# A change to a kernel

A Trainium2 kernel in raw Bass. Each change is traced through the code before it is run; then its result is given, and at the end why.

## The inputs

From the reference program:

~~~python
D_MODEL = 1024
BATCH = 1
SEQ = 1024
DEPTH = 2
N_META = 16
HEAD_DIM = 64
N_HEADS = D_MODEL // HEAD_DIM
N_A_LAYERS = DEPTH // 2
N_B_LAYERS = DEPTH - N_A_LAYERS
DECAY_LORA = 64
ICLR_LORA = 64
VRES_LORA = 32
Q_BLOCK = 128
NORM_EPS = 1e-6
GN_EPS = 64e-5
A_IN_WIDTH = 4 * D_MODEL + DECAY_LORA + ICLR_LORA
kernel_name = "yoco_rwkv7_fox_hybrid"
_drawn_inputs = setup_inputs
def setup_inputs(seed: int = 0) -> dict:
    key = jax.random.key(seed)
    ks = iter(jax.random.split(key, 40))
    D, H, NA, NB = D_MODEL, N_HEADS, N_A_LAYERS, N_B_LAYERS
    def nrm(shape, scale):
        return scale * jax.random.normal(next(ks), shape, jnp.float32)
    def unif(shape):
        return jax.random.uniform(next(ks), shape, jnp.float32, 0.05, 0.95)
    return {
        "x": nrm((BATCH, SEQ, D), 1.0),
        "meta_tokens": nrm((N_META, D), 1.0),
        "a_norm": 1.0 + nrm((NA, D), 0.1),
        "a_w_in": nrm((NA, D, A_IN_WIDTH), D ** -0.5),
        "a_shift_mu": unif((NA, A_IN_WIDTH)),
        "a_vres_down": nrm((NA - 1, D, VRES_LORA), D ** -0.5),
        "a_vres_mu": unif((NA - 1, VRES_LORA)),
        "a_vres_up": nrm((NA - 1, VRES_LORA, D), VRES_LORA ** -0.5),
        "a_vres_bias": 0.5 + nrm((NA - 1, D), 0.1),
        "a_decay_up": nrm((NA, DECAY_LORA, D), 0.5 * DECAY_LORA ** -0.5),
        "a_decay_bias": -0.5 + nrm((NA, D), 0.5),
        "a_iclr_up": nrm((NA, ICLR_LORA, D), ICLR_LORA ** -0.5),
        "a_iclr_bias": nrm((NA, D), 0.1),
        "a_k_k": 0.85 + nrm((NA, D), 0.05),
        "a_k_a": 1.0 + nrm((NA, D), 0.05),
        "a_r_k": nrm((NA, D), 0.1),
        "a_gn_w": 1.0 + nrm((NA, D), 0.1),
        "a_gn_b": nrm((NA, D), 0.02),
        "a_w_out": nrm((NA, D, D), 0.5 * D ** -0.5),
        "kv_norm": 1.0 + nrm((D,), 0.1),
        "kv_w": nrm((D, 2 * D + H), D ** -0.5),
        "kv_f_bias": 3.0 + nrm((H,), 0.5),
        "k_norm": 1.0 + nrm((HEAD_DIM,), 0.1),
        "b_norm": 1.0 + nrm((NB, D), 0.1),
        "b_w_in": nrm((NB, D, 2 * D), D ** -0.5),
        "b_q_norm": 1.0 + nrm((NB, HEAD_DIM), 0.1),
        "b_w_out": nrm((NB, D, D), 0.5 * D ** -0.5),
    }
def setup_inputs(seed=0):
    import zlib
    import numpy as np
    out = dict(_drawn_inputs(seed))
    spreads = {}
    factors = {'meta_tokens': 3.75,
     'a_decay_up': 3.6,
     'a_iclr_bias': 5.31,
     'a_k_k': 8.0,
     'a_k_a': 4.152,
     'a_gn_b': 8.0,
     'kv_norm': 4.775,
     'kv_f_bias': 2.835,
     'k_norm': 8.0,
     'b_norm': 4.862,
     'b_q_norm': 7.581}
    for name, (base, spread) in spreads.items():
        noise = np.random.default_rng([zlib.crc32(name.encode()), seed]).standard_normal(out[name].shape)
        drawn = base * np.exp(spread * noise) if base else spread * noise
        out[name] = __import__('jax').numpy.asarray(drawn.astype(out[name].dtype))
    for name, factor in factors.items():
        out[name] = (out[name] * factor).astype(out[name].dtype)
    return out
~~~

## The kernel

This version passes the check below. Parts that the changes do not touch are left out, as marked.

~~~python
from contextlib import ExitStack
import numpy as np
import concourse.bass as bass
from concourse import mybir
F32 = mybir.dt.float32
F32R = mybir.dt.float32r
BF16 = mybir.dt.bfloat16
ALU = mybir.AluOpType
ACT = mybir.ActivationFunctionType
AX = mybir.AxisListType
P = 128
D = 1024
SEQ = 1024
META = 16
T = SEQ + META
HD = 64
H = D // HD
KO = D // P
SEG = 348
TP = 3 * SEG
CH = 64
NT = 9
OFF = NT * P - T
TW = OFF + TP
LORA = 64
A_COLS = 4 * D + 2 * LORA
RMS_EPS = 1e-6
GN_EPS = 64e-5
KK_FLOOR = 1e-12
C_DECAY = float(np.exp(-0.5)) / 2
LN_SCALE = 2.0 ** 20
MASKED = -1e30
SCALE = HD ** -0.5
(Q_MUR, Q_MUK, Q_MUV, Q_MUZ, Q_DB, Q_IB, Q_KK, Q_KA, Q_RK, Q_GW, Q_GB,
 Q_NR, Q_NK, Q_NV, Q_NZ, Q_HDB, Q_HIB, Q_NKA) = range(18)
NQ = 18
ROW_LORA, ROW_AN, ROW_KVN, ROW_BN, ROW_KN, ROW_QN, NROWS = 88, 89, 97, 105, 113, 114, 115
C_LORA = NQ * KO
C_AN, C_KVN, C_BN, C_KN, C_QN, C_NLORA = (C_LORA + 1, C_LORA + 9, C_LORA + 17, C_LORA + 25,
                                          C_LORA + 26, C_LORA + 27)
NCOLS = C_LORA + 28
# ... lines 42 to 56 left out
        self.proj_done = sem("proj_done")
# ... lines 58 to 152 left out
        self.f_logit = sem("f_logit")
# ... lines 154 to 165 left out
        self.b_done = sem("b_done")
        self.b_evac = sem("b_evac")
# ... lines 168 to 177 left out
        self.smax = sem("smax")
        self.mcol_ready = sem("mcol_ready")
        self.m_row_done = sem("m_row_done")
        self.m_row = sem("m_row")
# ... lines 182 to 199 left out
def build(nc, x, meta, rows, w_in, up, w_out, kv_w, f_bias, b_w_in, b_w_out, ident_d, masks_d, levels_d,
          causal_d, out):
    ctx = ExitStack()
    with ctx:
        def sb(name, shape, dt=F32):
            return ctx.enter_context(nc.sbuf_tensor(name, shape, dt))
        S = Signals(lambda name: ctx.enter_context(nc.semaphore(name)))
        X_LOADED = (S.x_loaded0, S.x_loaded1, S.x_loaded2, S.x_loaded3)
        W_LOADED = (S.w_loaded0, S.w_loaded1)
        O_LOADED, FIN_STORED = (S.o_loaded0, S.o_loaded1), (S.fin_stored0, S.fin_stored1)
        XT_LOADED = (S.xt_loaded0, S.xt_loaded1)
        P_DONE, P_MASKED = (S.p_done0, S.p_done1), (S.p_masked0, S.p_masked1)
        X_DONE, X_COPIED = (S.x_done0, S.x_done1), (S.x_copied0, S.x_copied1)
        H_LOADED, C_ROWS = (S.h_loaded0, S.h_loaded1), (S.c_rows0, S.c_rows1)
        xt_scr = nc.dram_tensor("xt_scr", (P, KO * TP), F32, kind="Internal").ap()
        oa_scr = nc.dram_tensor("oa_scr", (KO, P, TP), F32, kind="Internal").ap()
        ob_scr = nc.dram_tensor("ob_scr", (KO, P, SEQ), F32, kind="Internal").ap()
        c_scr = nc.dram_tensor("c_scr", (H, 2, TP), F32, kind="Internal").ap()
# ... lines 218 to 231 left out
        EPS_RMS, EPS_GN, LN_BACK = (cst[:, i:i + 1] for i in range(3))
# ... lines 233 to 238 left out
        ARENA = 24288
        with nc.sbuf_tensor("arena", [P, ARENA], F32) as arena:
# ... lines 241 to 246 left out
        EXTRA = slice(HD, HD + 3)
        ARENA_B = 13848
        arena_b = sb("arena_b", [P, ARENA_B])
        chi, clo = (a[:, 2:4, :, :].rearrange("p s k c -> p (s k c)")[:, 0:TP] for a in (wh, wl))
        ps = ctx.enter_context(nc.psum_tensor("ps", [P, 8, 512], F32))
        at = [0]
        def carve(n):
            at[0] += n
            assert at[0] <= ARENA, at[0]
            return arena[:, at[0] - n:at[0]]
        def carve_b(n):
            at[0] += n
            assert at[0] <= ARENA_B, at[0]
            return arena_b[:, at[0] - n:at[0]]
# ... lines 261 to 269 left out
        SEG_T = [(0, META + 2 * P)] + [(META + i * P, META + (i + 2) * P) for i in (2, 4, 6)]
        NSEG, SW = len(SEG_T), META + 2 * P
# ... lines 272 to 295 left out
        at[0] = 0
        kb, qb, zb, vb, bsq, brs, zg = (carve_b(TP) for _ in range(7))
        vflat = [carve_b(NT * P).rearrange("p (t x) -> p t x", t=NT) for _ in range(2)]
        pt = [carve_b(512) for _ in range(4)]
        ob, den = carve_b(SEQ), carve_b(SEQ)
        mcol = carve_b(KO)
        mpart = carve_b(3 * KO)
# ... lines 303 to 311 left out
        G = [ps[:, 0:3, 0:SEG], ps[:, 3:6, 0:SEG]]
        GO = [ps[:, 1:4, 0:SEG], ps[:, 4:7, 0:SEG]]
        def seg3(a):
            return a.rearrange("p (c t) -> p c t", c=3)
        def param(c, n=1):
            return params[:, c:c + n]
        def q(i):
            return pp[:, i:i + 1]
        def f32(a):
            return a.bitcast(F32)
        TILE_TOK = [META] + [P] * KO
        TILE_AT = [0] + [META + P * i for i in range(KO)]
        STATS = ((0, 4), (4, NT))
        PARTS_X = [(0, 4), (4, 7), (7, NT)]
        PART_T = [(TILE_AT[a], TILE_AT[b - 1] + TILE_TOK[b - 1]) for a, b in PARTS_X]
        N_XN = len(PARTS_X) * KO
        N_XL = N_XN // 2
        tmp_x = [sq2[i // 2][:, (i % 2) * TP // 2:(i % 2 + 1) * TP // 2] for i in range(4)]
        N_A = 1
        N_AO = N_A + 4 * KO
        N_F = N_AO + KO
        N_B = N_F + 1
        N_BO = N_B + 4 * KO
        A_ORDER = [Q_MUK, Q_MUV, Q_MUR, Q_MUZ]
        UNITS = [(qb_, kt) for qb_ in range(2) for kt in range(4 * qb_ + 5)]
        NU = len(UNITS)
        def unit(w):
            qb_, kt = UNITS[w]
            q0 = max(qb_ * 512, kt * P - META)
            n_q = qb_ * 512 + 512 - q0
            off = META + q0 - kt * P
            return min(P, T - kt * P), q0, n_q, off, max(0, min(P - off, n_q))
        KSEG = [(t, i, 512 * i, min(512 * i + 512, META + (t + 1) * P)) for t in range(KO)
                for i in range(-(-(META + (t + 1) * P) // 512))]
        NS = len(KSEG)
        L_VROW1, L_K, L_SK, L_Q, L_SQ, L_V, L_VROW0, L_Z = 0, 2, 5, 8, 11, 14, 17, 19
        NCH = 22
        B_G, B_SM, B_ST, B_PV = (0, 1), (2, 3), (4, 5), (6, 7)
        def chunk(p, local):
            return NCH * p + NCH - 2 + local
        GROUPS = [(0, 1), (2, 3), (4,), (5, 6), (7, 8), (9, 10), (11, 12), (13,)]
        def proj(j, i, *between):
            return [("proj", j, i, 0), *between, ("proj", j, i, 1)]
        def order(e, more):
            maxima = iter([("smax", 1 - e, i) for i in range(NS)])
            def m(n):
                return [next(maxima) for _ in range(n)]
            fill = [[] for _ in GROUPS]
            if e == 0:
                fill[0] = [("vrow", 1, 0), ("vrow", 1, 1), ("stackk", 1), ("stackq", 1)]
                if more:
                    fill[1] = proj(0, 0)
                    fill[2] = m(2) + proj(0, 1, *m(2))
                    fill[3] = m(2) + proj(0, 2, *m(2))
                    fill[4] = ([("sumsq", 0, i) for i in range(3)] + [("den", 1), ("rsq", 0)] + m(1) + proj(1, 0, *m(2)))
                    fill[5] = [("norm", 0)] + m(2) + proj(1, 1, *m(1))
                    fill[6] = [("maxrow", 1)] + proj(1, 2) + [("gated", 1)]
                    fill[7] = [("gate",)]
                else:
                    fill[1] = [("wsplit",)]
                    fill[2] = m(3)
                    fill[3] = m(3) + [("orow", 0)]
                    fill[4] = m(3) + [("den", 1), ("orow", 1)]
                    fill[5] = m(3) + [("gated", 1), ("orow", 2)]
                    fill[6] = m(2) + [("gate",), ("orow", 3)]
                    fill[7] = [("maxrow", 1)]
            elif more:
                fill[0] = [("sumsq", 1, i) for i in range(3)] + [("den", 0), ("rsq", 1)] + proj(2, 0) + [("stackk", 0)]
                fill[1] = proj(2, 1) + [("norm", 1), ("stackq", 0)]
                fill[2] = proj(2, 2) + [("gated", 0)]
                fill[3] = [("vrow", 0, 0), ("vrow", 0, 1)] + m(2) + proj(3, 0, *m(2))
                fill[4] = m(2) + proj(3, 1, *m(2))
                fill[5] = m(2) + [("proj", 3, 2, 0)] + m(2)
                fill[6] = m(2) + [("wsplit",)]
                fill[7] = [("maxrow", 0), ("proj", 3, 2, 1)]
            else:
                for i in range(3):
                    fill[1 + i] = [("orow", 4 + i)]
                fill[2] = [("den", 0), ("gated", 0)] + fill[2]
            steps = [("scores", e, 0)]
            for g in range(len(GROUPS)):
                steps += fill[g]
                if g + 1 < len(GROUPS):
                    steps += [("scores", e, g + 1)]
                steps += [("weighted", e, g)]
            return steps
        def first_round():
            def of(j):
                return sum([proj(j, i) for i in range(3)], [])
            return (of(0) + [("sumsq", 0, i) for i in range(3)] + [("rsq", 0), ("norm", 0), ("forget",)]
                    + of(1) + [("sumsq", 1, i) for i in range(3)] + [("rsq", 1), ("norm", 1)]
                    + [("stackk", 0)] + proj(2, 0) + proj(2, 1) + [("stackq", 0)] + proj(2, 2)
                    + [("vrow", 0, i) for i in range(2)]
                    + [("smax", 0, i) for i in range(5)] + of(3)
                    + [("smax", 0, i) for i in range(5, NS)] + [("maxrow", 0)])
        LEVELS = 6
        B_SY, B_R, B_P, B_M, B_GA = 0, (1, 2), 3, (4, 5), (6, 7)
        XT_, X_ = 0, 1
# ... lines 410 to 412 left out
        S_COLS, Y_AT, META_AT = slice(0, CH), 4 * CH, 6 * CH
        HALVES = (slice(0, CH), slice(CH, P))
        A_BA, A_BR, A_KA, A_KR = (slice(i * CH, (i + 1) * CH) for i in range(4))
        R_A, R_B, R_K, R_V, R_Q = range(5)
        AFTER_A = 3 * 4 * KO
        def head(e):
            return slice(e * HD, (e + 1) * HD)
        def tiles(s_):
            return [(0, 2 * s_ + 1), (1, 2 * s_ + 2)] + ([(2, 0)] if s_ == 0 else [])
        def blocks(s_):
            return [(2 * j + e, j, e) for j, _ in tiles(s_) for e in range(2)]
        def far(x, c):
            return HALVES[c if x == 0 else 1 - c]
        def p_cols(x, n=1):
            return slice(AT_0 + x * CH, AT_0 + (x + n) * CH)
        def xt_cols(nb, x, n=1):
            return slice(AT_0 + (x - nb) * CH, AT_0 + (x - nb + n) * CH)
        def local_cols(u):
            c0 = (u if u < 3 else 2 - u % 2) * P
            return slice(c0, c0 + P)
        def tiles_before(p, s_):
            return NT * p + (2 * s_ + 1 if s_ else 0)
        def unit_back(p, s_, n):
            return (p, s_ - n) if s_ >= n else (p - 1, s_ - n + NSEG)
        def level(p, s_, l):
            return 3 * (NSEG * p + s_) + l % 3
        PARTS = ((0, 3), (3, 6), (6, KO))
        FRONT_IN = [[("decay",), ("k", 0)],
# ... lines 441 to 447 left out
        FRONT_ONLY = ([("low",)] + FRONT_IN[0] + FRONT_IN[1] + [("first", 2, 0), ("first", 2, 1)] + FRONT_IN[2]
                      + [("first", 3, 0), ("first", 3, 1)] + sum(FRONT_IN[3:6], []) + [("rsqrt",)]
                      + sum(FRONT_IN[6:], []))
        EARLY = [[], [("p", 0)], [("x", 0), ("q",)], [("p", 1)], [("x", 1)], [("p", 2)], [("x", 2)], []]
        LATE = [[("p", 3)], [("x", 3)], [("p", 4)], [("x", 4)], [("p", 5)], [("x", 5)], [("wu",)], [("mm",)]]
        BOTH = [[], [("px", 0, 3)], [("px", 4, 0)], [("px", 1, 4)], [("px", 5, 1)], [("px", 2, 5)], [("wx",)], []]
        CHAIN = [[("chain", 1)], [("chain", 2)], [("chain", 3)], [("y",)], [], [], [], []]
# ... lines 455 to 490 left out
        def last_round_order():
            steps, row = [], 0
            for st_ in round_order(NSEG - 1, True, True, True, False, False):
                steps.append(st_)
                if st_[0] in ("x", "wu"):
                    steps.append(("orow", row))
                    row += 1
            return steps
        def tail_order():
            pieces = [("ao", m, k) for k in range(KO - 1) for m in range(2)]
            steps = []
            for st_ in round_order(1, False, False, True, False, False):
                steps.append(st_)
                if st_[0] in ("chain", "y", "gn1"):
                    steps.append(pieces.pop(0))
            return steps + pieces
        block = ctx.enter_context(nc.Block())
        @block.sync
        def _(sp_):
# ... lines 510 to 519 left out
            def load_w(n, src, slot, wait):
                if wait is not None:
                    sync.wait_ge(S.w_lo, wait)
                    if not isinstance(wait, int):
                        sync.sem_inc(S.w_asked, 1)
                sync.dma_start(wr[:, slot, :, 0:src.shape[2]], src).then_inc(W_LOADED[slot], 16)
# ... lines 526 to 567 left out
            def load_h(m):
                if m >= 2:
                    sync.wait_ge(S.fin_sum, m - 1)
                sync.dma_start(hres[m % 2], xt_scr[:, m * TP + META:m * TP + T]).then_inc(H_LOADED[m % 2], 16)
# ... lines 572 to 602 left out
            def scale_w(slot, gain, loaded, width=P):
                pool.wait_ge(W_LOADED[slot], loaded)
                pool.tensor_tensor(wr[:, slot, :, 0:width], wr[:, slot, :, 0:width],
                                   param(gain, KO).unsqueeze(2).to_broadcast([P, KO, width]),
                                   ALU.mult).then_inc(S.w_scaled, 1)
# ... lines 608 to 679 left out
            def scale_b(q_, j):
                scale_w((N_B + j) % 2, (C_KVN, C_BN)[j % 2], 32 * q_ + 16 * ((N_B + j) // 2 + 1))
# ... lines 682 to 700 left out
            def store_ob(p, e):
                pool.wait_ge(S.o_gated, 2 * p + e + 2)
                pool.dma_start(ob_scr[p][head(e), :], ob[head(e), :]).then_inc(S.ob_stored, 16)
                pool.wait_ge(S.ob_stored, 16 * (2 * p + e) + 16)
                pool.sem_inc(S.ob_free, 1)
# ... lines 706 to 723 left out
        def _(act):
            def split_hi(slot, loaded, scaled, hi_free, width=P, slot_hi=None):
                if scaled is None:
                    act.wait_ge(W_LOADED[slot], loaded)
                else:
                    act.wait_ge(S.w_scaled, scaled)
                if hi_free is not None:
                    act.wait_ge(S.proj_done, hi_free + AFTER_A)
                act.activation(wh[:, slot if slot_hi is None else slot_hi, :, 0:width], wr[:, slot, :, 0:width], ACT.Copy).then_inc(S.w_hi, 1)
            def normalise():
                act.wait_ge(S.h_sumsq, len(PARTS_X) + 1)
                act.activation(seg3(rstd), G[0], ACT.Ln, scale=1.0 / D, bias=EPS_RMS).then_inc(S.h_ln, 1)
                act.wait_ge(S.h_ln, 3)
                act.activation(rstd, rstd, ACT.Exp, scale=-0.5).then_inc(S.h_rstd, 1)
                for k in range(KO):
                    act.wait_ge(S.xn_mul, N_XN + k + 1)
                    act.activation(xh[:, k, :], sq2[k % 2], ACT.Copy).then_inc(S.x_hi, 1)
            def split_a(q_, j, half, after):
                act.wait_ge(W_LOADED[(N_A + j) % 2], 32 * q_ + 16 * ((N_A + j) // 2 + 1))
                if after is not None:
                    act.wait_ge(S.proj_done, after)
                k = slice(4 * half, 4 * half + 4)
                act.activation(wh[:, j, k, :], wr[:, (N_A + j) % 2, k, :], ACT.Copy)\
                    .then_inc(S.w_hi if half else S.w_half, 1)
            def load_x(t):
                act.dma_start(xrow[t], x[(t - 1) * P:t * P, :]).then_inc(X_LOADED[t % 4], 16)
# ... lines 750 to 787 left out
            act.wait_ge(S.proj_done, 1)
            act.activation(mut_lo[:, 2 * SEG + 1:], G[0][:, 2, :], ACT.Copy, scale=param(C_LORA)).then_inc(S.mu_done, 1)
            act.wait_ge(S.shifted, 1)
            for t0, t1 in ((0, SEG_T[0][1]), (SEG_T[0][1], TP)):
                act.activation(lo[0:LORA, t0:t1], lo[0:LORA, t0:t1], ACT.Tanh).then_inc(S.lora_tanh, 1)
            def split_row(r, k):
                act.wait_ge(O_LOADED[k % 2], 16 * (KO // 2 * (r // 2) + k // 2 + 1))
                src = osq[k % 2] if r == 1 else obq[k % 2]
                act.activation(xh[:, k, 0:src.shape[1]], src, ACT.Copy).then_inc(S.x_hi, 1)
            def round_act_a(p, s_, steps):
# ... lines 798 to 806 left out
                def mu(j, name):
                    act.wait_ge(S.proj_done, 4 * F + j + 2)
                    if not begin:
                        act.wait_ge(S.shifted, 4 * F - 4 + j + 2)
                        act.wait_ge(S.mu_done, 4 * F - 4 + j + 2)
                    m = n + 2 if s1 else n
                    act.activation(mut[j][:, 1:m], ps[:, B_GA[(0, 1, 0, 0)[j]], 0:m - 1], ACT.Copy, scale=q(name))\
                        .then_inc(S.mu_done, 1)
                def copy_up(pair):
                    src = upall[:, pair * P:(pair + 1) * P] if isinstance(pair, int) else upall[:, bass.ds(pair * P, P)]
                    act.activation(upf, src, ACT.Copy).then_inc(S.up_copied, 1)
                for st_ in steps:
# ... lines 819 to 873 left out
                    elif kind == "rsqrt":
# ... lines 875 to 878 left out
                        if norm:
                            act.wait_ge(S.kk_guard, F + 1)
                            act.activation(bon_s, bon_s, ACT.Ln, scale=LN_SCALE).then_inc(S.kk_ln, 1)
                        if group:
                            act.wait_ge(S.gn_var, n2 + 1)
# ... lines 884 to 970 left out
            def split_b(p, j):
                act.wait_ge(S.w_scaled, 4 * p + 6 + j)
                act.wait_ge(S.b_done, NCH * p + (15, 20, 25, 31)[j])
                act.activation(wh[:, (N_B + j) % 2, :, :], wr[:, (N_B + j) % 2, :, :], ACT.Copy).then_inc(S.w_hi, 1)
            def round_act(p, steps, c_next):
                first = p < 0
                for st_ in steps:
                    kind = st_[0]
# ... lines 979 to 986 left out
                    elif kind == "orow":
                        if st_[1] == 0:
                            act.wait_ge(S.b_done, NCH * KO - 2)
                        split_row(3, st_[1])
                    elif kind == "proj":
                        j, i, half = st_[1:]
                        n_ = chunk(p, (L_K, L_Q, L_V, L_Z)[j] + i)
                        if i == 0 and j < 3 and half == 0:
                            if first and j == 0:
                                split_hi((N_B + 1) % 2, None, 3, N_B)
                            else:
                                split_b(p, j + 1)
                        if half == 0:
                            continue
                        act.wait_ge(S.b_done, n_ + 1)
                        if i == 0 and not first:
                            if j < 2:
                                act.wait_ge(S.stacked, 10 * p + (6, 10)[j])
                            elif j == 3:
                                act.wait_ge(S.bz_gate, p + 1)
                        bank = i if first and j == 0 else B_G[(i + (L_K, L_Q, L_V, L_Z)[j]) % 2]
                        act.activation((kb, qb, vb, zb)[j][:, i * SEG:(i + 1) * SEG], ps[:, bank, 0:SEG],
                                       ACT.Copy).then_inc(S.b_evac, 1)
                        if i == 2 and j < 2:
                            act.wait_ge(S.b_evac, n_ + 1)
                            if j:
                                act.wait_ge(S.b_done, chunk(p, L_SK) + 3)
                            act.activation(bsq, (kb, qb)[j], ACT.Square).then_inc(S.hn_sq, 1)
                    elif kind == "sumsq":
                        j, i = st_[1:]
                        local = (L_SK, L_SQ)[j] + i
                        n_ = chunk(p, local)
                        act.wait_ge(S.b_done, n_ + 1)
                        if i == 0 and not (first and j == 0):
                            act.wait_ge(S.hn_full, 2 * p + 2 + j)
                        act.activation(brs[:, i * SEG:(i + 1) * SEG], ps[:, B_G[local % 2], 0:SEG], ACT.Ln,
                                       scale=1.0 / HD, bias=EPS_RMS).then_inc(S.b_evac, 1)
                    elif kind == "den":
                        n_ = 2 * (p - st_[1]) + st_[1]
                        if n_ >= 0:
                            act.wait_ge(S.pv_read, 2 * n_ + 2)
                            act.activation(den[head(st_[1]), :], den[head(st_[1]), :], ACT.Ln).then_inc(S.d_ln, 1)
                            if ("rsq", 1 - st_[1]) not in steps:
                                act.wait_ge(S.d_ln, n_ + 1)
                                act.activation(den[head(st_[1]), :], den[head(st_[1]), :], ACT.Exp, scale=-1.0)\
                                    .then_inc(S.d_recip, 1)
                    elif kind == "forget":
                        act.wait_ge(S.f_logit, 1)
                        act.activation(f_a[0:H, :], f_in[0:H, :], ACT.Abs).then_inc(S.f_abs, 1)
                        act.wait_ge(S.f_abs, 1)
                        act.activation(f_a[0:H, :], f_a[0:H, :], ACT.Exp, scale=-1.0).then_inc(S.f_abs, 1)
                        act.wait_ge(S.f_abs, 2)
                        act.activation(f_a[0:H, :], f_a[0:H, :], ACT.Ln, bias=1.0).then_inc(S.f_ln, 1)
                        act.wait_ge(S.c_scaled, 1)
                        act.activation(chi[0:H, :], f_b[0:H, :], ACT.Copy).then_inc(S.c_hi, 1)
                    elif kind == "rsq":
                        j = st_[1]
                        act.wait_ge(S.b_evac, chunk(p, (L_SK, L_SQ)[j]) + 3)
                        act.activation(brs, brs, ACT.Exp, scale=-0.5).then_inc(S.hn_rstd, 1)
                        n_ = 2 * p - 1 + j
                        if ("den", 1 - j) in steps and n_ >= 0:
                            act.wait_ge(S.d_ln, n_ + 1)
                            act.activation(den[head(1 - j), :], den[head(1 - j), :], ACT.Exp, scale=-1.0)\
                                .then_inc(S.d_recip, 1)
                    elif kind == "stackk":
                        e = st_[1]
                        q_ = p + 1 - e
                        d = slice(e * HD, (e + 1) * HD)
                        if first:
                            act.wait_ge(S.setup_bp, 8)
                            act.wait_ge(S.c_stored, 32)
# ... lines 1058 to 1060 left out
                    elif kind == "stackq":
# ... lines 1062 to 1065 left out
                        act.activation(qa[e][d, :], qb[d, :], ACT.Copy).then_inc(S.st_hi, 1)
                    elif kind == "vrow":
                        e, i = st_[1:]
                        local = (L_VROW0, L_VROW1)[e] + i
                        act.wait_ge(S.b_done, chunk(p, local) + 1)
                        if p + e > 0:
                            act.wait_ge(S.pv_done, NU * (2 * p + 1 - e))
                        c = slice(e * HD, (e + 1) * HD)
                        bank = ps[:, B_G[local % 2], :]
                        if i == 0:
                            act.activation(vflat[e][:, 0:7, c], bank[:, 0:7 * HD].rearrange("p (t c) -> p t c", c=HD),
                                           ACT.Copy).then_inc(S.b_evac, 1)
                        else:
                            act.activation(vflat[e][:, 7, c], bank[:, 0:HD], ACT.Copy)
                            act.activation(vflat[e][0:META, 8, c], bank[0:META, HD:2 * HD], ACT.Copy)\
                                .then_inc(S.b_evac, 1)
                    elif kind == "gate":
                        act.wait_ge(S.o_gated, 2 * p + 1)
                        act.wait_ge(S.b_evac, chunk(p - 1, L_Z) + 3)
                        act.activation(zg, zb, ACT.Tanh, scale=0.5).then_inc(S.bz_tanh, 1)
                    elif kind == "maxrow":
                        e = st_[1]
                        q_ = p + 1 - e
                        for a in range(2):
                            act.wait_ge(S.m_row_done, 4 * q_ + 2 * e + a + 1)
                            act.activation(qb2[e][HD:HD + 1, META + a * 512:META + (a + 1) * 512], ps[0:1, B_SM[a], :],
                                           ACT.Copy, scale=-1.0).then_inc(S.m_row, 1)
                    elif kind == "scores":
                        e, g = st_[1:]
                        for i, w in enumerate(GROUPS[g]):
                            n_k, q0, n_q, _, _ = unit(w)
                            n_ = NU * (2 * p + e) + w
                            act.wait_ge(S.st_done, n_ + 1)
                            if n_ >= 4:
                                act.wait_ge(S.pv_done, n_ - 3)
                            act.activation(pt[n_ % 4][0:n_k, 0:n_q], ps[0:n_k, B_ST[i], 0:n_q], ACT.Exp,
                                           scale=SCALE).then_inc(S.p_exp, 1)
                    elif kind == "weighted":
# ... lines 1104 to 1106 left out
                        if kt == 4 * qb_ + 4:
# ... lines 1108 to 1112 left out
                            act.wait_ge(S.pv_done, NU * (2 * p + e) + w + 1)
                            act.activation(den[b, c], ps[o, B_PV[qb_], :], ACT.Copy).then_inc(S.pv_read, 1)
            round_act(-1, first_round(), [c_scr[0], None])
            split_b(0, 0)
# ... lines 1117 to 1133 left out
        def _(dve):
            def split_lo(slot, n, width=P, raw=None):
                dve.wait_ge(S.w_hi, n + 1)
                dve.tensor_tensor(wl[:, slot, :, 0:width], wr[:, slot if raw is None else raw, :, 0:width],
                                  f32(wh[:, slot, :, 0:width]), ALU.subtract).then_inc(S.w_lo, 1)
            def normalise():
                dve.wait_ge(S.h_rstd, 3)
                def lo(k):
                    dve.wait_ge(S.x_hi, N_XN + KO + k + 1)
                    dve.tensor_tensor(xl[:, k, :], sq2[k % 2], f32(xh[:, k, :]), ALU.subtract).then_inc(S.x_lo, 1)
                for k in range(KO):
                    if k >= 2:
                        lo(k - 2)
                        dve.wait_ge(S.x_lo, N_XL + KO + k - 1)
                    dve.tensor_tensor(sq2[k % 2], h_t[:, k, :], rstd, ALU.mult).then_inc(S.xn_mul, 1)
                lo(KO - 2)
                lo(KO - 1)
            def row_diag(t):
                n = TILE_TOK[t]
                dve.tensor_scalar(diag[t][0:n, 0:n], ident[0:n, 0:n], row_stat[0:n, t:t + 1], None, ALU.mult)\
                    .then_inc(S.x_diag, 1)
            def x_normed(i):
                c, k = i // KO, i % KO
                t0, t1 = PART_T[c]
                dve.wait_ge(S.h_sumsq, c + 1)
                if i >= 4 and i % 2:
                    dve.wait_ge(S.setup_pool, 6 + (i - 4) // 2 + 1)
                elif i >= 4:
                    dve.wait_ge(S.x_lo, (i - 4) // 2 + 1)
                dve.scalar_tensor_tensor(tmp_x[i % 4][:, 0:t1 - t0], h_t[:, k, t0:t1], param(C_AN + k),
                                         ps[:, 4 + c, 0:t1 - t0], ALU.mult, ALU.mult).then_inc(S.xn_mul, 1)
            def x_low(i):
                (t0, t1), k = PART_T[i // KO], i % KO
                dve.wait_ge(S.x_hi, i + 1)
                dve.tensor_tensor(xl[:, k, t0:t1], tmp_x[i % 4][:, 0:t1 - t0], f32(xh[:, k, t0:t1]), ALU.subtract)\
                    .then_inc(S.x_lo, 1)
# ... lines 1170 to 1240 left out
            def split_lo_a(q_, j, half):
                k = slice(4 * half, 4 * half + 4)
                if half:
                    dve.wait_ge(S.w_hi, 4 * q_ + N_A + j + 1)
                else:
                    dve.wait_ge(S.w_half, 4 * q_ + j + 1)
                lo_ = dve.tensor_tensor(wl[:, j, k, :], wr[:, (N_A + j) % 2, k, :], f32(wh[:, j, k, :]), ALU.subtract)
                if half:
                    lo_.then_inc(S.w_lo, 1)
# ... lines 1250 to 1259 left out
            def split_row(r, k):
                dve.wait_ge(S.x_hi, N_XN + KO * (r - 1) + k + 1)
                src = osq[k % 2] if r == 1 else obq[k % 2]
                dve.tensor_tensor(xl[:, k, 0:src.shape[1]], src, f32(xh[:, k, 0:src.shape[1]]), ALU.subtract)\
                    .then_inc(S.x_lo, 1)
# ... lines 1265 to 1275 left out
                def shift(out_, j, keep):
                    dve.wait_ge(S.mu_done, 4 * F + j + 2)
                    c = slice(2, n + 2) if s1 else slice(0, n)
                    dve.scalar_tensor_tensor(out_, ps[:, B_GA[(0, 1, 0, 0)[j]], c], q(keep), mut[j][:, c],
                                             ALU.mult, ALU.add).then_inc(S.shifted, 1)
                def start_pair():
                    dve.tensor_copy(gp[:, :], pp[:, Q_GW:Q_GW + 2]).then_inc(S.gn_params, 1)
# ... lines 1283 to 1355 left out
                        def mask(lo_, hi_):
                            m = masks[:, lo_:hi_].unsqueeze(1).unsqueeze(1).to_broadcast([P, 2, nj, hi_ - lo_])
                            return dve.tensor_tensor(am[:, :, j0:j0 + nj, lo_:hi_], got[:, :, :, lo_:hi_], m, ALU.mult)
# ... lines 1359 to 1474 left out
            g = G[N_F % 2]
            dve.tensor_scalar(seg3(f_in[0:H, :]), g[0:H], fb_in[0:H, :], None, ALU.add).then_inc(S.f_logit, 1)
            dve.memset(vflat[0][:, :, HD:], 1.0).then_inc(S.setup_b, 1)
            dve.memset(vflat[1][:, :, 0:HD], 1.0).then_inc(S.setup_b, 1)
# ... lines 1479 to 1482 left out
            def round_dve(p, steps):
                for st_ in steps:
# ... lines 1485 to 1496 left out
                    elif kind == "forget":
                        dve.wait_ge(S.f_logit, 1)
                        dve.wait_ge(S.f_abs, 1)
                        dve.tensor_scalar(f_in[0:H, :], f_in[0:H, :], 0.0, None, ALU.min).then_inc(S.f_min, 1)
# ... lines 1501 to 1535 left out
                    elif kind == "smax":
# ... lines 1537 to 1540 left out
                        dve.tensor_reduce(mpart[:, 3 * t + part:3 * t + part + 1], ps[:, B_SM[i % 2], 0:k1 - k0],
                                          AX.X, ALU.max).then_inc(S.smax, 1)
                        if i == NS - 1:
                            dve.wait_ge(S.smax, base + NS)
                            dve.tensor_reduce(mcol, mpart.rearrange("p (t i) -> p t i", i=3), AX.X, ALU.max)\
                                .then_inc(S.mcol_ready, 1)
# ... lines 1547 to 1557 left out
                    elif kind == "gated":
                        b, q_ = head(st_[1]), p - st_[1]
                        n_ = 2 * q_ + st_[1]
                        if n_ >= 0:
                            dve.wait_ge(S.d_recip, n_ + 1)
                            dve.wait_ge(S.pv_free, 2 * n_ + 2)
                            dve.scalar_tensor_tensor(ob[b, :], ob[b, :], 0.5, den[b, :], ALU.mult, ALU.mult)\
                                .then_inc(S.o_scaled, 1)
                            dve.wait_ge(S.o_scaled, n_ + 1)
                            dve.wait_ge(S.bz_gate, q_ + 1)
                            dve.tensor_tensor(ob[b, :], ob[b, :], zg[b, META:T], ALU.mult).then_inc(S.o_gated, 1)
# ... lines 1569 to 1586 left out
        def _(pe):
            def products(group, slot, width=P, segs=3, seg=SEG, channels=range(KO)):
                for c in range(segs):
                    acc = group[0:width, c, 0:seg]
                    t = slice(c * seg, (c + 1) * seg)
                    for k in channels:
                        pe.matmul(acc, wh[:, slot, k, 0:width], xh[:, k, t], start=(k == 0), stop=False)
                        pe.matmul(acc, wl[:, slot, k, 0:width], xh[:, k, t], start=False, stop=False)
                        mm = pe.matmul(acc, wh[:, slot, k, 0:width], xl[:, k, t], start=False, stop=(k == KO - 1))
                return mm
            def over(group, lhs, src):
                for c in range(3):
                    mm = pe.matmul(group[:, c, :], lhs, src[:, c * SEG:(c + 1) * SEG], start=True, stop=True)
                return mm
            pe.wait_ge(S.consts_loaded, 96)
            pe.transpose(ps[:, 7, 0:NROWS], prow[0:NROWS, :], ident[0:NROWS, 0:NROWS]).then_inc(S.param_tr, 1)
            def spread(c):
                a, b = PARTS_X[c]
                pe.wait_ge(S.x_diag, 4 if c == 0 else NT)
                for t in range(a, b):
                    n, t0 = TILE_TOK[t], TILE_AT[t] - TILE_AT[a]
                    mm = pe.matmul(ps[:, 4 + c, t0:t0 + n], all_ones[0:n, :], diag[t][0:n, 0:n], start=True, stop=True,
                                   skip_group_check=True)
                mm.then_inc(S.h_sumsq, 1)
# ... lines 1611 to 1638 left out
            def round_pe_a(p, s_, steps):
# ... lines 1640 to 1651 left out
                p_even, p_odd = (ps[:, b, 0:n + 2 if s1 else n] for b in B_GA)
                def product(j, bank, part):
                    if part == 0:
                        pe.wait_ge(S.w_lo, 4 * q_ + N_A + j + 2)
                    t = slice(t0 - 2 if s1 else t0, t1)
                    for k in range(*PARTS[part]):
                        pe.matmul(bank, wh[:, j, k, :], xh[:, k, t], start=(k == 0), stop=False)
                        pe.matmul(bank, wl[:, j, k, :], xh[:, k, t], start=False, stop=False)
                        mm = pe.matmul(bank, wh[:, j, k, :], xl[:, k, t], start=False, stop=(k == KO - 1))
                    if part == 2:
                        mm.then_inc(S.proj_done, 1)
# ... lines 1663 to 1679 left out
                def x_ready(l):
                    h = l // 3
                    pu, su = (early, late)[h]
                    pe.wait_ge(P_MASKED[h], level(pu, su, l) + 1)
                    if l == 1:
                        pe.wait_ge(X_COPIED[0], level(pu, su, 0) + 1)
                    if l == 3 and has_early:
                        pe.wait_ge(S.ar_masked, 5 * p + s_ + 2)
                    elif l > 3 and has_early:
                        pe.wait_ge(X_COPIED[0], level(*early, l - 4) + 1)
                    elif h == 0 and has_late:
                        pe.wait_ge(X_COPIED[1], level(*late, l) + 1)
                def wu_ready():
                    pe.wait_ge(X_COPIED[1], level(*late, LEVELS - 1) + 1)
                    pe.wait_ge(S.q_copied, n1 + 1)
                    if has_early:
                        pe.wait_ge(P_MASKED[0], level(*early, 2) + 1)
                def p_seed(nb):
                    pe.matmul(ps[:, B_P, 0:nb * CH], identb[:, :],
                              identc[:, :].unsqueeze(1).to_broadcast([P, nb, CH]), start=True, stop=False,
                              skip_group_check=True)
                def p_block(l, block):
                    x, j, e = block
                    pu, su = (early, late)[l // 3]
                    for c, hc in enumerate(HALVES):
                        to = p_banks[far(x, c), p_cols(x)] if l else ps[hc, B_P, x * CH:(x + 1) * CH]
                        mm = pe.matmul(to, am2[su % 2][hc, e, j, A_BA], xs2[su % 2][hc, X_, x, :] if l else ident[hc, hc],
                                       start=(l > 0), stop=True, skip_group_check=True)
                    return mm
# ... lines 1709 to 1721 left out
                def x_block(l, block):
                    x, h = block[0], l // 3
                    su = (early, late)[h][1]
                    for c, hc in enumerate(HALVES):
                        r = far(x, c)
                        mm = pe.matmul(x_banks[hc, p_cols(x)], xs2[su % 2][r, XT_, x, :], pm2[h][r, x, :], start=True,
                                       stop=True, skip_group_check=True)
                    return mm
                def q_block(block):
                    x, j, e = block
                    for hc in HALVES:
                        mm = pe.matmul(ps[hc, B_R[0], x * CH:(x + 1) * CH], am[hc, e, j, A_KA],
                                       rows_sb[hc, j, R_V, head(e)], start=True, stop=True, skip_group_check=True)
                    return mm
# ... lines 1736 to 2037 left out
            for k in range(KO):
# ... lines 2039 to 2042 left out
                for i in range(3):
                    t = slice(i * SEG, (i + 1) * SEG)
                    pe.matmul(G[0][:, i, :], wh[:, N_B % 2, k, :], xh[:, k, t], start=(k == 0), stop=False)
                    pe.matmul(G[0][:, i, :], wl[:, N_B % 2, k, :], xh[:, k, t], start=False, stop=False)
                    mm = pe.matmul(G[0][:, i, :], wh[:, N_B % 2, k, :], xl[:, k, t], start=False, stop=(k == KO - 1))
                    if k == KO - 1:
                        mm.then_inc(S.b_done, 1)
            def round_pe(p, steps):
                first = p < 0
                for st_ in steps:
                    kind = st_[0]
                    if first and st_[0:2] == ("proj", 0):
                        continue
                    if kind in ("proj", "sumsq", "vrow"):
                        j, i = st_[1:3]
                        local = {"proj": (L_K, L_Q, L_V, L_Z), "sumsq": (L_SK, L_SQ), "vrow": (L_VROW0, L_VROW1)}[kind][j] + i
                        bank = ps[:, B_G[local % 2], :]
                        if st_[3:] != (1,):
                            pe.wait_ge(S.b_evac, chunk(p, local) - 1)
                    if kind == "proj":
                        slot = (N_B + j) % 2
                        if i == 0 and st_[3] == 0:
                            pe.wait_ge(S.w_lo, 4 * p + 4 + N_B + j + 2)
                        t = slice(i * SEG, (i + 1) * SEG)
                        half = st_[3]
                        for k in range(4 * half, 4 * half + 4):
                            pe.matmul(bank[:, 0:SEG], wh[:, slot, k, :], xh[:, k, t], start=(k == 0), stop=False)
                            pe.matmul(bank[:, 0:SEG], wl[:, slot, k, :], xh[:, k, t], start=False, stop=False)
                            mm = pe.matmul(bank[:, 0:SEG], wh[:, slot, k, :], xl[:, k, t], start=False,
                                           stop=(k == KO - 1))
                        if half:
                            mm.then_inc(S.b_done, 1)
                    elif kind == "sumsq":
                        if i == 0:
                            pe.wait_ge(S.hn_sq, 2 * p + 3 + j)
                        pe.matmul(bank[:, 0:SEG], head_ones[:, :], bsq[:, i * SEG:(i + 1) * SEG], start=True, stop=True)\
                            .then_inc(S.b_done, 1)
                    elif kind == "vrow":
                        d = slice(j * HD, (j + 1) * HD)
                        if i == 0:
                            pe.wait_ge(S.b_evac, chunk(p - j, L_V) + 3)
                        pe.sem_inc(S.begun, 1)
                        for t in range(7) if i == 0 else range(7, NT):
                            n_k, c0 = min(P, T - t * P), (t - 7 * i) * HD
                            mm = pe.transpose(bank[0:n_k, c0:c0 + HD], vb[d, t * P:t * P + n_k], ident[d, d])
                        mm.then_inc(S.b_done, 1)
                    elif kind == "smax":
                        e, i = st_[1:]
                        q_ = p + 1 - e
                        base = NS * (2 * q_ + e)
                        t, _, k0, k1 = KSEG[i]
                        bank = ps[:, B_SM[i % 2], :]
                        if i == 0:
                            pe.wait_ge(S.stacked, 10 * q_ + 5 * e + 3)
                            pe.wait_ge(C_ROWS[e], 16 * q_ + 16)
                            if not first:
                                pe.wait_ge(S.m_row, 4 * q_ + 2 * e)
                        elif i >= 2:
                            pe.wait_ge(S.smax, base + i - 1)
                        m0 = META + t * P
                        mm = pe.matmul(bank[:, 0:k1 - k0], qc2[e][0:HD + 3, m0:m0 + P], kb2[e][0:HD + 3, k0:k1],
                                       start=True, stop=(k1 <= m0), skip_group_check=True)
                        if k1 > m0:
                            c0 = max(m0, k0)
                            mm = pe.matmul(bank[:, c0 - k0:k1 - k0], identb[:, :], causal[:, P + c0 - m0:P + k1 - m0],
                                           start=False, stop=True, skip_group_check=True)
                        mm.then_inc(S.smax_done, 1)
                    elif kind == "maxrow":
                        e = st_[1]
                        pe.wait_ge(S.mcol_ready, 2 * (p + 1 - e) + e + 1)
                        for a in range(2):
                            for t in range(4):
                                mm = pe.transpose(ps[0:1, B_SM[a], t * P:(t + 1) * P], mcol[:, 4 * a + t:4 * a + t + 1],
                                                  ident[:, :])
                            mm.then_inc(S.m_row_done, 1)
                    elif kind == "scores":
                        e, g = st_[1:]
                        n0 = NU * (2 * p + e) + GROUPS[g][0]
                        if g == 0:
                            pe.wait_ge(S.m_row, 4 * p + 2 * e + 2)
                            pe.wait_ge(S.stacked, 10 * p + 5 * e + 5)
                        if n0:
# ... lines 2125 to 2137 left out
                    elif kind == "weighted":
                        e, g = st_[1:]
                        for w in GROUPS[g]:
                            qb_, kt = UNITS[w]
                            n_k, q0, n_q, _, _ = unit(w)
                            n_ = NU * (2 * p + e) + w
                            pe.wait_ge(S.p_exp, n_ + 1)
                            if w == 0:
                                pe.wait_ge(S.b_evac, chunk(p - 1 + e, (L_VROW0, L_VROW1)[e]) + 2)
                            if kt == 0 and 2 * p + e:
                                for sem in (S.pv_free, S.pv_read):
                                    pe.wait_ge(sem, 2 * (2 * p + e) + qb_ - 1)
                            pe.matmul(ps[:, B_PV[qb_], q0 - 512 * qb_:512], vflat[e][0:n_k, kt, :],
                                      pt[n_ % 4][0:n_k, 0:n_q], start=(kt == 0), stop=(kt == 4 * qb_ + 4),
                                      skip_group_check=True).then_inc(S.pv_done, 1)
            round_pe(-1, first_round())
# ... lines 2154 to 2158 left out
            def back(m):
                pe.wait_ge(S.fin_sum, m + 1)
                if m >= 2:
                    pe.wait_ge(S.fin_evac, m - 1)
                for t in range(KO):
                    mm = pe.transpose(ps[:, 4 + 2 * (m % 2) + t // 4, (t % 4) * P:(t % 4 + 1) * P],
                                      fin[m % 2][:, t * P:(t + 1) * P], ident[:, :])
                mm.then_inc(S.fin_tr, 1)
            def bank_pair(m):
                return ps[:, 2 * (m % 2):2 * (m % 2) + 2, :]
# ... lines 2169 to 2182 left out
def kernel(**inputs):
# ... lines 2184 to 2186 left out
    rows = np.concatenate(
# ... lines 2188 to 2190 left out
        + [a["a_shift_mu"][0][4 * D:].reshape(1, P), a["a_norm"][0].reshape(-1, P),
           a["kv_norm"].reshape(-1, P), a["b_norm"][0].reshape(-1, P),
           np.tile(a["k_norm"], 2)[None], np.tile(a["b_q_norm"][0], 2)[None]], axis=0)
# ... lines 2194 to 2196 left out
    masks = np.tile(np.concatenate([strict, upto, strict, upto], axis=1), (2, 1)).astype(np.float32)
# ... lines 2198 to 2201 left out
    levels = np.concatenate([np.tile(m[:CH, :CH], (2, 1)) for m in lev], axis=1).astype(np.float32)
# ... lines 2203 to 2214 left out
    for name, v in arrays.items():
        v = np.ascontiguousarray(v)
        feeds[f"in_{name}"] = v
        aps[name] = nc.dram_tensor(f"in_{name}", v.shape, mybir.dt.from_np(v.dtype), kind="ExternalInput").ap()
    aps["out"] = nc.dram_tensor("out_0", (SEQ, D), F32, kind="ExternalOutput").ap()
# ... lines 2220 to 2223 left out
~~~

## The check

Each version is built for the chip and then run in the instruction-level simulator with its race detector on. The run must end, and the outputs must be finite and agree with the reference within bounds. A version can fail by a data race, a semaphore race, a deadlock, NaN or inf, wrong values, a read of memory that it has not written, or a refusal by the build. The simulator fills memory that was never written with NaN and refuses most reads of bytes that still belong to an earlier tile.

## Change 1, to the kernel above

~~~diff
--- before.py
+++ after.py
@@ -350,6 +350,9 @@
         def chunk(p, local):
             return NCH * p + NCH - 2 + local
         GROUPS = [(0, 1), (2, 3), (4,), (5, 6), (7, 8), (9, 10), (11, 12), (13,)]
+        def sumsq_bank(i, n_):
+            return B_SM[i] if i < 2 else B_G[n_ % 2]
+        M_FIRST = 8
         def proj(j, i, *between):
             return [("proj", j, i, 0), *between, ("proj", j, i, 1)]
         def order(e, more):
@@ -363,7 +366,7 @@
                     fill[1] = proj(0, 0)
                     fill[2] = m(2) + proj(0, 1, *m(2))
                     fill[3] = m(2) + proj(0, 2, *m(2))
-                    fill[4] = ([("sumsq", 0, i) for i in range(3)] + [("den", 1), ("rsq", 0)] + m(1) + proj(1, 0, *m(2)))
+                    fill[4] = ([("sumsq", 0, i) for i in range(3)] + [("den", 1), ("rsq", 0)] + proj(1, 0, *m(2)) + m(1))
                     fill[5] = [("norm", 0)] + m(2) + proj(1, 1, *m(1))
                     fill[6] = [("maxrow", 1)] + proj(1, 2) + [("gated", 1)]
                     fill[7] = [("gate",)]
@@ -1019,7 +1022,7 @@
                         act.wait_ge(S.b_done, n_ + 1)
                         if i == 0 and not (first and j == 0):
                             act.wait_ge(S.hn_full, 2 * p + 2 + j)
-                        act.activation(brs[:, i * SEG:(i + 1) * SEG], ps[:, B_G[local % 2], 0:SEG], ACT.Ln,
+                        act.activation(brs[:, i * SEG:(i + 1) * SEG], ps[:, sumsq_bank(i, local), 0:SEG], ACT.Ln,
                                        scale=1.0 / HD, bias=EPS_RMS).then_inc(S.b_evac, 1)
                     elif kind == "den":
                         n_ = 2 * (p - st_[1]) + st_[1]
@@ -2056,8 +2059,8 @@
                     if kind in ("proj", "sumsq", "vrow"):
                         j, i = st_[1:3]
                         local = {"proj": (L_K, L_Q, L_V, L_Z), "sumsq": (L_SK, L_SQ), "vrow": (L_VROW0, L_VROW1)}[kind][j] + i
-                        bank = ps[:, B_G[local % 2], :]
-                        if st_[3:] != (1,):
+                        bank = ps[:, sumsq_bank(i, local) if kind == "sumsq" else B_G[local % 2], :]
+                        if kind == "vrow" or kind == "proj" and st_[3] == 0 and (i or j not in (1, 2)):
                             pe.wait_ge(S.b_evac, chunk(p, local) - 1)
                     if kind == "proj":
                         slot = (N_B + j) % 2
@@ -2075,6 +2078,10 @@
                     elif kind == "sumsq":
                         if i == 0:
                             pe.wait_ge(S.hn_sq, 2 * p + 3 + j)
+                            if not first and j == 0:
+                                pe.wait_ge(S.smax, NS * (2 * p + 1) + M_FIRST)
+                            elif not first:
+                                pe.wait_ge(S.m_row, 4 * p + 4)
                         pe.matmul(bank[:, 0:SEG], head_ones[:, :], bsq[:, i * SEG:(i + 1) * SEG], start=True, stop=True)\
                             .then_inc(S.b_done, 1)
                     elif kind == "vrow":
@@ -2099,6 +2106,10 @@
                                 pe.wait_ge(S.m_row, 4 * q_ + 2 * e)
                         elif i >= 2:
                             pe.wait_ge(S.smax, base + i - 1)
+                        if e == 0 and i == 0:
+                            pe.wait_ge(S.b_evac, chunk(p, L_SQ) + 2)
+                        elif e == 1 and i == M_FIRST and p < KO - 1:
+                            pe.wait_ge(S.b_evac, chunk(p, L_SK) + 2)
                         m0 = META + t * P
                         mm = pe.matmul(bank[:, 0:k1 - k0], qc2[e][0:HD + 3, m0:m0 + P], kb2[e][0:HD + 3, k0:k1],
                                        start=True, stop=(k1 <= m0), skip_group_check=True)
~~~

### Trace

1. The hunks in order.
 - `sumsq_bank(i, n_)`: sum-of-squares pieces 0 and 1 get banks `B_SM` = 2, 3; piece 2 keeps `B_G[n_ % 2]` (banks 0, 1). `M_FIRST = 8`.
 - `fill[4]` of `order(0, more)`: `m(1)` moves from before `proj(1, 0, *m(2))` to after it.
 - ACT "sumsq": the Ln reads through `sumsq_bank`.
 - PE prologue: `bank` through `sumsq_bank`; the `b_evac` wait stays for vrow and for proj half 0, except `j` in (1, 2) with `i == 0`.
 - PE "sumsq" piece 0: outside the first round, waits on `S.smax` (j = 0) or `S.m_row` (j = 1).
 - PE "smax": waits on `b_evac` at e = 0, i = 0 and at e = 1, i = 8 with p < 7.

2. Numbering. `chunk(p, local)` = 22p + 20 + local, so `chunk(-1, L_K)` = 0. Locals are K 2–4, SK 5–7, Q 8–10, SQ 11–13, V 14–16. SK now goes to banks 2, 3, 1 and SQ to banks 2, 3, 1. PE and ACT both pass `local`, so they choose the same bank: local 7 and local 13 both give `B_G[1]` = 1.

3. Does removing the `b_evac` wait expose banks 0 and 1? Piece 2 of SK goes to bank 1, last used by K1 (local 3). PE first waits `pe.wait_ge(S.hn_sq, 2 * p + 3 + j)`. The matching Square is issued after `act.wait_ge(S.b_evac, n_ + 1)` for i = 2, so K0–K2 have all been read. Q0 goes to bank 0, last used by K2 (local 4), and is covered by the same wait, because sumsq precedes `proj(1, 0)` on PE in both `first_round` and `fill[4]`. SQ piece 2 on bank 1 follows Q1, and V0 on bank 0 follows Q2; both are covered by `hn_sq` for j = 1. Q1 (local 9) still waits `chunk - 1`, which covers chunks through SK2 on bank 1; V1 likewise covers SQ2. That part holds.

4. `NS`: the key lengths 144, 272, 400 need one segment each; 528, 656, 784, 912 two each; 1040 three. The total is 14. Maxima taken before `fill[4]` are 4 + 4 = 8 (i = 0..7), then 3 in `fill[4]` and 3 in `fill[5]`, making 14 as before.

5. Steady round, j = 0: is bank 2 or 3 still being reduced? PE waits `S.smax >= NS*(2p+1) + 8`. For e = 1, `q_ = p` and base = 14(2p+1), so segments 0..7 have been reduced by DVE. The next user is i = 8, now placed inside `proj(1, 0)`, and it waits `b_evac >= chunk(p, L_SK) + 2`, meaning SK0 and SK1 have been read. i = 9 follows on in-order PE. No overlap here.

6. Steady round, j = 1, in `fill[0]` of `order(1)`: banks 2 and 3 last held the `maxrow` of e = 1. ACT increments `m_row` at 4p+2+a+1, ending at 4p+4, which is the awaited value. The next smax is e = 0, i = 0; it waits `chunk(p, L_SQ) + 2`, covering SQ0 and SQ1. The banks are free again by then.

7. Could the new waits form a cycle? In `fill[4]`, i = 8 needs ACT's Ln of SK1, which needs PE's SK1 matmul, earlier on PE. ACT's Ln also needs `hn_full`, from the previous norm. The smax 0..7 reduces that sumsq awaits belong to earlier fills. At p = 7 there is no sumsq and the guard `p < KO - 1` drops the wait. No cycle shows in the printed lines; the smax head of `round_dve` is left out.

8. First round, `p = -1`, where both new PE sumsq waits are skipped (`if not first`). What do banks 2 and 3 hold before SK0 and SK1?
 - Bank 2: the first K projection writes `G[0][:, i, :]`, banks 0–2. ACT reads them with `bank = i if first and j == 0`, and the Square follows all three evacuations. `hn_sq >= 1` therefore orders SK0 after the read of bank 2.
 - Bank 3: `N_A` = 1, `N_AO` = 33, `N_F` = 41, so `g = G[N_F % 2]` is `G[1]` = `ps[:, 3:6, 0:SEG]`, banks 3, 4, 5. DVE reads it: `dve.tensor_scalar(seg3(f_in[0:H, :]), g[0:H], ...).then_inc(S.f_logit, 1)`. The read covers bank 3, partitions 0–15, columns 0–347.

9. Is that DVE read ordered before SK1's write of bank 3? Trace back from SK1. PE `round_pe(-1, first_round())` skips `("proj", 0)`, so its first work is sumsq 0, whose only wait is `hn_sq >= 1`. That comes from ACT's Square, preceded by `b_evac >= 3` (ACT's own) and `b_done >= 1..3` (PE's K matmuls). ACT also runs `split_hi((N_B + 1) % 2, None, 3, N_B)` first: it waits `w_scaled >= 3`, whose printed scaling waits only for the weight load, and `proj_done >= 42 + 96`, which says the forget projection was written, not read. None of these is signalled by DVE after its read.

10. Does any other wait carry `f_logit` to PE in time? ACT waits for it only in "forget", which follows `("rsq", 0), ("norm", 0)` in `first_round` and so follows PE's sumsq. DVE's next `w_lo` is awaited by PE first at `proj(1, 0)`, also later. In the kernel before the change the first write of bank 3 in this round was smax i = 1, behind `C_ROWS[0] >= 16` at i = 0; those rows come from the forget logits, so the read was ordered there.

11. Unseen lines: 2039–2042 in the K loop and 1479–1482 on DVE are left out, so an ordering wait in them cannot be excluded. The printed K loop is k-outer and writes only `G[0]`, which has no need of `f_logit`. Everything between it and sumsq 0 on PE is printed and names no such wait.

12. Size of the hazard: after the K matmuls ACT must run three evacuations and a 1044-wide Square, so timing alone probably lets DVE finish. That is not an ordering. The Trainium skill's PSUM page asks for semaphore guarding by bank and quadrant: a TensorE write and a VectorE read of one bank and quadrant collide. Here even the bytes overlap, in partitions 0–15 of bank 3.

13. Remaining places: first-round SQ0 and SQ1 reuse banks 2 and 3 after ACT's Ln of SK0 and SK1, which precede Square(Q) on ACT, so `hn_sq >= 2` closes them. New operands are fp32 PSUM outputs of 348 columns within a bank, legal for TensorE and for ACT reads.

14. Weighing: steady rounds are guarded by `smax`, `m_row` and `b_evac`. The first round leaves SK1's write of bank 3 unordered with DVE's read of the forget logits. The forecast is a data race on PSUM bank 3, met in the first B round; the doubt left is the few unseen lines.

Verdict before the run: it fails with a data race (chance of passing: 21 in 100).

### Result

The version failed with a data race.

~~~text
PsumBankConflict: PSUM bank conflict (core 0): PE WRITE(ps) and the earlier DVE READ(ps) both use PSUM bank 3, partitions 0-31, and nothing orders them: the earlier instruction is DVE instruction #1495 and engine PE is only synchronized with DVE instructions through #1494.
Prior Instruction I-8559 : DVE TensorScalarPtr wait:S[proj_done]>=138 out=[dt.float32@arena_b_set+6264:[[13848, 16], [1, 1044]]] in=[dt.float32@ps_set+1536:[[4096, 16], [512, 3], [1, 348]], dt.float32@fb_in_set:[[1, 16], [1, 1]]] op0=AluOpType.add reverse0=False op1=AluOpType.bypass reverse1=False apply_transpose=False is_tensor_scalar_addr=False is_scalar_tensor_tensor=False is_tensor_tensor_scan=False negate_second_output=False  update:S[f_logit]++1
Current Instruction I-24550 :  PE Matmult out=[dt.float32@ps_set+1536:[[4096, 128], [1, 348]]] in=[dt.float32@arena_b_set+4524:[[13848, 128], [1, 348]], dt.float32@head_ones_set:[[128, 128], [1, 128]]] start_tensor_calc=True stop_tensor_calc=True tile_size=(128, 128) tile_position=(0, 0)  update:S[b_done]++1
~~~

## Trying a fix

Steps 8 to 10 found this fault. The prior DVE instruction, #1495, is the `f_logit` addition reading `G[1]` from offset 1536, bank 3. The current PE Matmult, reading `head_ones`, is SK1 writing that bank. PE is synchronized only through #1494. `sumsq_bank` moved SK1 there; the `if not first` guards give the first round no wait, so PE must wait for `f_logit`.

~~~diff
--- before.py
+++ after.py
@@ -2083,4 +2083,6 @@
                             elif not first:
                                 pe.wait_ge(S.m_row, 4 * p + 4)
+                            elif j == 0:
+                                pe.wait_ge(S.f_logit, 1)
                         pe.matmul(bank[:, 0:SEG], head_ones[:, :], bsq[:, i * SEG:(i + 1) * SEG], start=True, stop=True)\
                             .then_inc(S.b_done, 1)
~~~

The wait stands on PE before SK0, so SK1 follows the DVE read whose completion raises `f_logit` to 1. That read waits for `proj_done` 138, already reached by earlier PE work, and PE is already synchronized with DVE #1494, so a cycle is unlikely. No count or space changes. The later bank handoffs have `hn_sq`, `smax`, `m_row` and `b_evac`; what remains is a second fault in steady rounds that the first one hid. Chance of passing: 89 in 100.

The patched version passed the check.

The run confirms that the new wait removes the reported conflict and that no second fault or deadlock shows in the simulator; the patched version was not run on a chip. The patch cures the fault. Placed before piece 0, it also holds SK0, whose bank 2 the read of the logits does not touch.

## Why change 1 failed

The deciding rule comes from the message and the Trainium skill's PSUM page: a TensorE write and a VectorE read of one bank and quadrant need a semaphore between them; for a write that comes second, the signal must be raised by the read's completion or by something ordered after it. Before the change, sums of squares stayed in banks 0 and 1, and smax reached the logits' bank behind `C_ROWS`. By that page an overlap on a chip raises `PSUM_COLLISION` and can give the read wrong data; whether the two would overlap in time was not run.

The trace in hindsight. The forecast was right. Steps 8 and 9 decided it: the first supplies the bank, the second the missing order. The recounts hold: `chunk(-1, L_K)` = 0, `NS` = 14, 8 maxima before `fill[4]`, 42 + 96 = 138. Step 3's "last used by K2" is false for the first round, where `bank = i if first and j == 0` puts K2 in bank 2 and K0 is the last user of bank 0; the same `hn_sq` wait covers K0, so the step's conclusion stands. Step 11's doubt about the left-out K-loop and DVE lines is settled by the message: nothing there orders the pair. Step 7 left open the unprinted head of smax in `round_dve`; the patched version passed with the same steady-round waits, so the simulator found no cycle there. Step 12's "timing alone probably lets DVE finish" is a guess, not run.

To carry over. When a change moves a write to another PSUM bank, find the bank's last accesses by other engines, those of the preceding phase included, and check for each round, the first included, that the write waits for a signal raised by the completion of those accesses or by something ordered after it, directly or through a chain of waits. A semaphore showing that the bank was written does not show that it was read.
